# A change to a kernel

A Trainium2 kernel in raw Bass. Each change is traced through the code before it is run; then its result is given, and at the end why.

## The inputs

From the reference program:

~~~python
D_MODEL = 1024
BATCH = 1
SEQ = 1024
DEPTH = 1
PLE_DIM = 256
GRID_W = 64
H_DIFF = 4
DH_DIFF = 64
DV_DIFF = 2 * DH_DIFF
H_NA = 8
DH_NA = 64
WIN_R = 8
WIN_C = 16
N_BUCKETS = 32
MAX_DIST = 128
Q_BLOCK = 128
W_A = H_DIFF * DV_DIFF
W_B = H_NA * DH_NA
D_MIX = W_A + W_B
SPLITS = (
    2 * H_DIFF * DH_DIFF,
    2 * H_DIFF * DH_DIFF,
    W_A,
    W_A,
    W_B,
    W_B,
    W_B,
    W_B,
)
D_IN = sum(SPLITS)
EPS = 1e-6
NEG = -1e30
_first_inputs = first_inputs
_narrow_inputs = first_inputs
DEPTH_2 = 2
HEAD_DIM = 64
MIX_WIDTH = D_MODEL
N_HEADS_DIL = (MIX_WIDTH // 2) // HEAD_DIM
DIL_CONFIGS = ((128, 1), (512, 4), (2048, 16))
N_HEADS_MLA = (MIX_WIDTH // 2) // HEAD_DIM
MLA_NOPE = HEAD_DIM
MLA_ROPE = HEAD_DIM // 2
MLA_V = HEAD_DIM
Q_LORA = D_MODEL // 4
KV_LORA = D_MODEL // 8
D_FF = 4 * D_MODEL
ROPE_THETA = 10000.0
NEG_INF = -1e30
IN_SPLITS = (N_HEADS_DIL * HEAD_DIM, N_HEADS_DIL * HEAD_DIM, N_HEADS_DIL * HEAD_DIM, Q_LORA, KV_LORA, MLA_ROPE)
def setup_inputs(seed=0):
    out = dict(first_inputs(seed))
    for name, value in second_inputs(seed + 1).items():
        if name != "x":
            out[name + "_2"] = value
    return out
def setup_inputs(seed=0):
    import zlib
    import numpy as np
    out = dict(_drawn_inputs(seed))
    spreads = {}
    factors = {'b_mod_2': 8.0,
     'g_norm_mix_2': 8.0,
     'w_in_2': 2.918,
     'g_q_dil_2': 8.0,
     'g_k_dil_2': 8.0,
     'g_cq_2': 8.0,
     'w_q_up_2': 8.0,
     'g_ckv_2': 8.0,
     'w_kv_up_2': 4.89,
     'g_q_nope_2': 8.0,
     'g_q_rope_2': 8.0,
     'g_k_nope_2': 8.0,
     'g_k_rope_2': 8.0,
     'w_out_2': 2.904,
     'g_norm_mlp_2': 8.0}
    for name, (base, spread) in spreads.items():
        noise = np.random.default_rng([zlib.crc32(name.encode()), seed]).standard_normal(out[name].shape)
        drawn = base * np.exp(spread * noise) if base else spread * noise
        out[name] = jnp.asarray(drawn.astype(out[name].dtype))
    for name, factor in factors.items():
        out[name] = (out[name] * factor).astype(out[name].dtype)
    return out
~~~

## The kernel

This version passes the check below. Parts that the changes do not touch are left out, as marked.

~~~python
import math
from contextlib import ExitStack
import numpy as np
import concourse.bass as bass
from concourse import mybir
F32 = mybir.dt.float32
F32R = mybir.dt.float32r
I32 = mybir.dt.int32
ALU = mybir.AluOpType
ACT = mybir.ActivationFunctionType
AX_X = mybir.AxisListType.X
P = 128
S = 1024
D = 1024
T = S // P
KC = D // P
DEPTH_2 = 2
EPS = 1e-6
NEG = -1e30
CREDIT = 4
# ... lines 21 to 38 left out
NOPE, ROPE, DQ = 64, 32, 96
Q_LORA, KV_LORA = 256, 128
C4 = Q_LORA + KV_LORA + ROPE
D_FF = 4 * D
HID = 256
MLP_STEPS = D_FF // HID
DIL_CONFIGS = ((128, 1), (512, 4), (2048, 16))
PIECE = 1024
RAW_SLOTS, W_SLOTS = 3, 6
N_IN1, N_OUT, N_GATE = 32, 8, 10
ST_SLOTS = 3
EARLY = 4
FIRST_PIECES = N_IN1 + N_OUT + N_GATE
# ... lines 52 to 65 left out
    L, k = divmod(n - FIRST_PIECES, LAYER_PIECES)
# ... lines 67 to 69 left out
def scaled(n):
    return scaled_before(n + 1) > scaled_before(n)
# ... lines 72 to 74 left out
    L, k = divmod(n - FIRST_PIECES, LAYER_PIECES)
    return n - N_UP * L - min(max(k - N_LAT, 0), N_UP)
def t5_bucket(rel):
    half, exact = N_BUCKETS // 2, N_BUCKETS // 4
# ... lines 79 to 110 left out
def build_program(nc, A, out):
# ... lines 112 to 126 left out
    with ExitStack() as ctx:
# ... lines 128 to 131 left out
        ident = sb("ident", [P, P])
        mhalf = sb("mhalf", [P, 16])
# ... lines 134 to 143 left out
        ABC = sb("ABC", [P, DEPTH_2, 4, KC])
        BM = sb("BM", [P, DEPTH_2, 6 * KC])
# ... lines 146 to 148 left out
        SCOL = sb("SCOL", [P, DEPTH_2, 8])
        ss = sb("ss", [P, 2, 16])
        rs = sb("rs", [P, 2, 16])
# ... lines 152 to 155 left out
        ss1 = sb("ss1", [P, T])
        rs1 = sb("rs1", [P, T])
        c1 = ExitStack()
        X = sb("X", [P, T, D], c=c1)
        c1.close()
        c1 = ExitStack()
        Y = sb("Y", [P, T, D], c=c1)
# ... lines 163 to 175 left out
        XTh, XTl = sb("XTh", [P, KC, S], F32R, c2), sb("XTl", [P, KC, S], F32R, c2)
# ... lines 177 to 180 left out
        XN = sb("XN", [P, 4, D], c=c3)
        NF = sb("NF", [P, 2, 512], c=c3)
# ... lines 183 to 206 left out
        G2 = sb("G2", [P, 2, 512], c=c3)
# ... lines 208 to 210 left out
        MT = sb("MT", [P, 2, 512], c=c3)
# ... lines 212 to 245 left out
        ND = sb("ND", [P, T, DIL_KEYS], c=c2)
# ... lines 247 to 263 left out
        posf = sb("posf", [P, T], c=c2)
# ... lines 265 to 273 left out
        ps = ctx.enter_context(nc.psum_tensor("ps", [P, 8, 512], F32))
        passed = sem("passed")
        started, out_stored = sem("started"), sem("out_stored")
        done = {k: sem(f"stage_done_{k}") for k in ("sp", "act", "dve", "pool", "pe")}
# ... lines 278 to 280 left out
        def sems(stage, names):
# ... lines 282 to 289 stand in the diff
        diff_loop = sems("diff", "used full max exp tr pta ptb pv out comb sq rs")
        heads_all = sems("heads", "full max exp tr hi lo vhi vlo ot ot_copied back out")
        loads = "ld0 ld1 vld0 vld1 pos"
        AT = {"diff": {**diff_loop, **sems("diff", "ld0 ld1")}, "na": {**heads_all, **sems("na", loads + " bias")},
              "dil": {**heads_all, **sems("dil", loads + " bias qc nd0 nd1 nd2")}, "mla": {**heads_all, **sems("mla", loads)}}
# ... lines 295 to 300 stand in the diff
        loop_sems = [s for d in (diff_loop, mlp_loop) for s in d.values()]
        block = ctx.enter_context(nc.Block())
        STAGES_1 = 6
# ... lines 304 to 315 stand in the diff
                e.wait_ge(w_ready, n - RAW_SLOTS + 1)
# ... lines 317 to 330 left out
        def w_split_high(e, n, guarded=True):
# ... lines 332 to 337 left out
            e.activation(w_high(n), w_raw(n), ACT.Copy).then_inc(w_rounded, 1)
        def w_scale(e, n):
            e.wait_ge(w_loaded[n % RAW_SLOTS], 16 * (n // RAW_SLOTS) + 16)
# ... lines 341 to 347 stand in the diff
        def w_split_low(e, n):
            if scaled(n):
# ... lines 350 to 357 stand in the diff
                    w_load(who.e, n)
                if who.key == "act":
                    w_split_high(who.e, n)
                if who.key == "pool":
                    w_split_low(who.e, n)
        def ahead(first):
            return 5 if first == N_IN1 + N_OUT else EARLY
        class Plan:
            def __init__(self, first, count, spans):
                self.due, step = {}, -1
                begin = {n: a for p0, p1, a, z in spans for n in range(p0, p1)}
                released = {ring_place(n): z for p0, p1, a, z in spans for n in range(p0, p1) if up_piece(n) is None}
                for n in range(first + ahead(first), first + count):
                    step = max(min(step + 1, begin[n] - 1), step)
                    if up_piece(n) is not None:
                        step = max(step, 3)
                    if up_piece(n) is None:
                        step = max(step, released.get(ring_place(n) - W_SLOTS, 0))
                    self.due[n] = step
# ... lines 377 to 380 left out
        def dense(e, bank, xcols, cell, width, K=KC, hi=None, lo=None, first=False, last=False):
            hi, lo = hi if hi is not None else XTh, lo if lo is not None else XTl
            j = None
            for kc in range(K):
# ... lines 385 to 393 left out
                if last and kc < K - 1 and cell(kc + 1)[0] != n:
                    j.then_inc(w_used, 1)
            return j
# ... lines 397 to 498 stand in the diff
                self.s, self.L, self.kinds, self.tiles, self.plan = PJ[name], L, kinds, tiles, plan
                self.nt = len(tiles)
# ... lines 501 to 525 left out
        def proj_pe(who, pj):
            e, s, L = who.e, pj.s, pj.L
            def transposes(n):
                kd, m = pj.kinds[pj.tiles[n][0]], pj.tr[n]
# ... lines 530 to 535 stand in the diff
            for n in range(pj.nt + 2):
                if n < pj.nt:
# ... lines 538 to 543 left out
                    if n >= 4:
                        e.wait_ge(s["free"], L * pj.nt + n - 3)
                    last = t == T - 1 and not kd["needs_latents"]
                    dense(e, ps[:, n % 4, 0:kd["w"]], tok(t), kd["cell"], kd["w"], K=kd["K"], hi=kd["hi"], lo=kd["lo"],
# ... lines 548 to 557 stand in the diff
                    pj.mod.fold(e, (n - MOD_LAG - 9) // KC)
# ... lines 559 to 562 left out
        def proj_act(who, pj):
            e, s, L = who.e, pj.s, pj.L
            def high(n):
                t = pj.tiles[n][1]
                kd, m = pj.kinds[pj.tiles[n][0]], pj.tr[n]
                e.wait_ge(s["tr"], L * pj.ntr + m + 1)
                if m >= ST_SLOTS:
                    e.wait_ge(stored(s, m), L * 64 * uses(pj.ntr, m) + 64 * (m // ST_SLOTS))
                for q, (r, c0, c1) in enumerate(kd["parts"]):
                    i = e.activation(kd["hi_dst"](t, m, q), ps[0:r, 4 + m % pj.banks, c0:c1], ACT.Copy, scale=kd["scale"](q))
                i.then_inc(s["hi"], 1)
# ... lines 574 to 625 left out
            def low(n):
                t = pj.tiles[n][1]
                kd, m = pj.kinds[pj.tiles[n][0]], pj.tr[n]
                e.wait_ge(s["hi"], L * pj.ntr + m + 1)
                for q, (r, c0, c1) in enumerate(kd["parts"]):
                    j = e.scalar_tensor_tensor(kd["lo_dst"](t, m, q), ps[0:r, 4 + m % pj.banks, c0:c1], kd["scale"](q),
                                               kd["hi_dst"](t, m, q).bitcast(F32), ALU.mult, ALU.subtract)
                j.then_inc(s["lo"], 1)
# ... lines 634 to 674 left out
                e.tensor_tensor(rs[:, m % 2, 0:g1], ss[:, m % 2, 0:g1], mhalf[:, 0:g1], ALU.pow).then_inc(s["rs"], 1)
# ... lines 676 to 710 left out
        def qk_kind(dst, gain, first, by_head=False):
# ... lines 712 to 727 left out
            def __init__(self, name, L, i, heads_per, iters, run=None):
                self.s, self.L, self.i = AT[name], L, i
                self.own_heads = (L * iters + i) * heads_per
                L = L if run is None else run
                self.n = heads_per * T
                self.hp = heads_per
                self.units = (L * iters + i) * self.n
                self.heads = (L * iters + i) * heads_per
                self.own_units = self.own_heads * T
                self.heads0 = i * heads_per
# ... lines 738 to 773 left out
        def head_loaded(e, a, h, amount):
            e.wait_ge((a.s["ld0"], a.s["ld1"])[h % 2], (a.own_heads + h - h % 2) * (amount // 2) + amount)
            e.sem_inc(passed, 1)
# ... lines 777 to 784 stand in the diff
                for q in loop_sems:
                    e.sem_inc(q, CREDIT)
                e.sem_inc(started, 1)
            e.wait_ge(started, 1)
            load_x(who)
# ... lines 790 to 821 stand in the diff
                         qk_kind(KA_d, LC[:, L, 17:18], qkv0 + 4), mq_kind(L, 1, up0 + 1), v_kind("v", VA_d, qkv0 + 8),
# ... lines 823 to 828 left out
# ... lines 829 to 849 stand in the diff
# ... lines 850 to 853 left out
            if who.key == "dve":
# ... lines 855 to 865 stand in the diff
                who.e.sem_inc(passed, 1)
# ... lines 867 to 1086 left out
                def squares(u):
                    e.wait_ge(s["pv"], a.c(u + 1))
                    e.wait_ge(s["rs"], a.c(u - 1))
                    e.activation(SQ3[:], ps[:, 6 + u % 2, 0:P], ACT.Square, scale=2.0 ** -40, accum_out=ss[:, 0, u % 2:u % 2 + 1]).then_inc(s["sq"], 1)
# ... lines 1091 to 1113 left out
                    e.tensor_tensor(rs[:, 0, c], rs[:, 1, c], ss[:, 1, c], ALU.mult).then_inc(s["rs"], 1)
# ... lines 1115 to 1118 left out
            def __init__(self, kind, run, nth):
                self.kind, self.s = kind, AT[kind]
                self.u0, self.g0, self.h0 = nth * N_UNITS, nth * N_GROUPS, nth * 8
                self.run, self.own = run, run * N_UNITS
                self.PTh, self.PTl, self.VS, self.VHL, self.OT = {
                    "na": (PTnh, PTnl, VSn, VHLn, OTn), "dil": (PTdh, PTdl, VSd, VHLd, OTd),
                    "mla": (PTmh, PTml, VSm, VHLm, OTm)}[kind]
                self.loads = {"na": 7, "dil": 5, "mla": 4}[kind]
                self.v_loads = {"na": 2, "dil": 3, "mla": 1}[kind]
                self.ycol = 0 if kind == "dil" else 512
# ... lines 1129 to 1133 left out
            def __init__(self, u):
                self.g = u % T // 4
                t = u % T
                self.first = na_tiles(t)[0] - 2 * self.g
                self.flat, self.width, self.nat, self.back = 0, NA_KEYS, 0, 768
                self.keys = [(slice(NA_START[t] * GRID_W, NA_START[t] * GRID_W + 512), 0),
                             (slice(NA_START[t] * GRID_W + 512, NA_START[t] * GRID_W + NA_KEYS), 512)]
                self.rest = [(slice(512, NA_KEYS), 0)]
                self.rest_rows = P
# ... lines 1143 to 1256 left out
            def high(u):
                G, r = divmod(u, 4)
                at = band(a, u)
                if r == 0:
                    ge(e, s["ot"], a.g0 + G - 1)
                c = slice(r * P, r * P + P)
                n = len(at.rest)
                e.wait_ge(s["tr"], 2 * (a.u0 + u) + 1)
                e.activation(a.PTh[:, G % 2, at.first:at.first + 4, c], ps[:, 4 + u % 2, :].rearrange("p (k q) -> p k q", q=P),
                             ACT.Copy).then_inc(s["hi"], 1)
                e.wait_ge(s["tr"], 2 * (a.u0 + u) + 2)
                rows = slice(0, at.rest_rows)
                e.activation(a.PTh[rows, G % 2, at.first + 4:at.first + 4 + n, c],
                             ps[rows, 7, 0:n * P].rearrange("p (k q) -> p k q", q=P), ACT.Copy).then_inc(s["hi"], 1)
# ... lines 1271 to 1517 left out
            def high(u):
                G, r = divmod(u, 4)
                if r == 0:
                    ge(e, s["ot"], a.g0 + G - 1)
                for b in range(2):
                    e.wait_ge(s["tr"], 2 * (a.u0 + u) + 1 + b)
                    e.activation(a.PTh[:, G % 2, 4 * b:4 * b + 4, r * P:r * P + P],
                                 ps[:, 4 + b, :].rearrange("p (k q) -> p k q", q=P), ACT.Copy).then_inc(s["hi"], 1)
# ... lines 1526 to 1552 left out
            def low(u):
                G, r = divmod(u, 4)
                for b in range(2):
                    e.wait_ge(s["hi"], 2 * (a.u0 + u) + 1 + b)
                    at = (slice(None), G % 2, slice(4 * b, 4 * b + 4), slice(r * P, r * P + P))
                    e.tensor_tensor(a.PTl[at], ps[:, 4 + b, :].rearrange("p (k q) -> p k q", q=P),
                                    a.PTh[at].bitcast(F32), ALU.subtract).then_inc(s["lo"], 1)
# ... lines 1560 to 1609 left out
        def distance_tables(who):
# ... lines 1611 to 1633 left out
            if who.key == "act":
                e.wait_ge(s["posf"], 1)
                for t in range(T):
# ... lines 1637 to 1640 left out
                    j.then_inc(s["abs"], 1)
        def dil_attention(who, L):
            e, key, s = who.e, who.key, AT["dil"]
# ... lines 1644 to 1650 stand in the diff
            if key == "sp":
                for slot in range(2):
                    e.dma_start(KMh[NOPE:DQ, slot, :].bitcast(F32), KR_d[0]).then_inc(s["pos"], 16)
# ... lines 1654 to 1657 left out
        def out_product(who, s, L, first, gated, turned):
            e, key = who.e, who.key
            n_t = 2 * T
            if key == "sp":
# ... lines 1662 to 1665 left out
                else:
                    e.dma_start(X[:], X_d.rearrange("t p d -> p t d")).then_inc(s["ld"], 16)
                    e.wait_ge(MD[L]["gst"], 32)
# ... lines 1669 to 1680 stand in the diff
                    j, t = divmod(n, T)
# ... lines 1682 to 1685 left out
                    dense(e, ps[:, n % 8, :], tok(t), in_cell(first + 4 * j, 2, 512), 512, first=(t == 0),
                          last=(t == T - 1)).then_inc(s["full"], 1)
                    if n in (0, 1):
# ... lines 1689 to 1694 stand in the diff
                for n in range(n_t):
# ... lines 1696 to 1698 left out
                    if gated is None:
                        e.tensor_tensor(X[:, t, c], ps[:, n % 8, :], X[:, t, c], ALU.add).then_inc(s["upd"], 1)
# ... lines 1701 to 1707 stand in the diff
                for k in range(2):
# ... lines 1709 to 1715 left out
            if key == "pool":
                for k in range(2):
                    e.wait_ge(s["th"], k + 1)
                    e.tensor_tensor(PLl[:, k, :], PR[:], PLh[:, k, :].bitcast(F32), ALU.subtract).then_inc(s["add"], 1)
# ... lines 1720 to 1732 stand in the diff
                    p0 = first + 5 * j
# ... lines 1734 to 1740 left out
                    dense(e, ps[:, 2 * (n % 4) + 1, :], tok(t), in_cell(p0 + 4, 2, 512), 512, K=2, hi=PLh, lo=PLl,
                          first=(t == 0)).then_inc(s["full"], 1)
                    if n in (0, 1):
# ... lines 1744 to 1757 stand in the diff
                    c = slice(j * 512, j * 512 + 512)
                    e.wait_ge(s["th"], 2 + n + 1)
                    e.drain()
                    e.tensor_scalar(G2[:, 1, :], G2[:, 0, :], 0.5, 0.5, ALU.mult, ALU.add)
# ... lines 1762 to 1768 stand in the diff
            def loaded(self, i):
                return self.s[f"ld{i % self.slots}"]
            def load(self, e, i):
                v, kc = divmod(i, KC)
# ... lines 1773 to 1776 left out
            def add(self, e, i):
                v, kc = divmod(i, KC)
                e.wait_ge(self.loaded(i), 16 * (i // self.slots) + 16)
                to, w, c = self.sums[:, v % 2, :], self.weights[:, i % self.slots, :], cact[:, kc:kc + 1]
# ... lines 1781 to 1858 left out
        def mkv_kind(L, half, piece):
# ... lines 1860 to 1865 left out
            return dict(kind="mkv", w=512, K=1, cell=lambda kc: (piece, 512 * half), hi=CKh, lo=CKl, needs_latents=True,
                        groups=[(0, 4, NOPE, 0)], step=128, nsum=4, eps=3, tr=[(P * b, 64) for b in range(4)],
# ... lines 1868 to 1876 left out
        def mlp_step(who, L, n0, step, turned):
            e, key, s = who.e, who.key, ML
# ... lines 1879 to 1885 stand in the diff
                        for n in (n0 + 4 + 2 * half, n0 + 5 + 2 * half):
# ... lines 1887 to 1902 left out
            if key == "pe":
                for half in range(2):
                    if mod and half == 1 and step >= 2 and step % 2 == 0 and step <= 12:
# ... lines 1906 to 1913 stand in the diff
                            e.wait_ge(w_ready, n0 + et + 1)
                        e.wait_ge(s["hf"], hs + k - 3)
                        bank = ps[:, k, :]
                        for kc in range(KC):
# ... lines 1918 to 1920 left out
                            xl = XTl[:, kc, half * 512:half * 512 + 512]
                            e.matmul(bank, w, xh, start=(kc == 0), stop=False)
# ... lines 1923 to 1928 stand in the diff
                    for q in range(8):
# ... lines 1930 to 1932 left out
                        bank = ps[:, 4 + (step * 16 + k) % (3 if mod else 4), :]
                        tq = slice((t % 4) * P, (t % 4) * P + P)
                        for et in range(2):
                            w = w_high(n0 + 2 + et)[:, col * 512:col * 512 + 512]
                            l = w_low(n0 + 2 + et)[:, col * 512:col * 512 + 512]
                            e.matmul(bank, Hh[:, half, et, tq], w, start=(et == 0), stop=False)
# ... lines 1939 to 1944 stand in the diff
# ... lines 1945 to 1952 left out
                for k in range(16):
                    t, col = divmod(k, 2)
                    cs = slice(col * 512, col * 512 + 512)
                    e.wait_ge(s["yfull"], ys + k + 1)
# ... lines 1957 to 1962 stand in the diff
# ... lines 1963 to 1968 left out
                    e.activation(Hh[:, half, et, :], QFm(k), ACT.Copy).then_inc(s["hh"], 1)
# ... lines 1970 to 1975 stand in the diff
                    e.wait_ge(s["hh"], hs + k + 1)
# ... lines 1977 to 1985 stand in the diff
            run(Eng(e, "sp"))
# ... lines 1987 to 2000 left out
        part = w[k0 * P:(k0 + k) * P, c0:c0 + c]
        part = part.reshape(k, P, -1).transpose(1, 0, 2).reshape(P, -1)
# ... lines 2003 to 2013 left out
    for L in range(DEPTH_2):
# ... lines 2015 to 2025 left out
def cols(a):
    return a.reshape(-1, P).T
# ... lines 2028 to 2062 left out
~~~

## The check

Each version is built for the chip and then run in the instruction-level simulator with its race detector on. The run must end, and the outputs must be finite and agree with the reference within bounds. A version can fail by a data race, a semaphore race, a deadlock, NaN or inf, wrong values, a read of memory that it has not written, or a refusal by the build. The simulator fills memory that was never written with NaN and refuses most reads of bytes that still belong to an earlier tile. The race detector takes semaphore waits and drains, with what follows from them, as order. Queue order serves between TensorE's matmuls and transposes, except in the row-tile case below; on another engine it does not order a compute instruction's write after an earlier compute instruction's read, whatever the distance. It also counts as data races, when nothing orders them, two engines on one PSUM bank and 32-partition quadrant, reads included; two matmuls from different row tiles of one tiling mode into one bank and quadrant; and two Pool instructions in which different Q7 cores both read or both write the same 16 partitions, the cores being counted from each operand's start partition. A wait on an engine's compute instruction covers its earlier compute instructions. Most reads of SBUF or PSUM bytes last written under another tensor's name are refused, padding included.

## Change 1, to the kernel above

~~~diff
--- before.py
+++ after.py
@@ -282,8 +282,7 @@
             return {n: sem(f"{stage}_{n}") for n in names.split()}
         PRE = sems("pre", "ld t5 t5v t5st tpst bst pos castp")
         TURN = sems("turn", "full hi lo")
-        NORM = sems("norm", "sq rs xn full f hi lo")
-        DT = sems("dist", "pos posf abs nd st0 st1")
+        NORM = sems("norm", "sq rs xn full f hi lo final")
         x_loaded, x_saved = sem("x_loaded"), sem("x_saved")
         proj_names = "full free sq sqf ss rs qn tr hi lo v vs0 vs1 vs2 vs3 st0 st1 st2"
         PJ = {n: sems(n, proj_names) for n in ("pj1", "pj2")}
@@ -295,6 +294,7 @@
         out_names = sems("out", "full upd")
         OU = {"out1": {**out_names, **sems("out1", "ld")}, "out2": {**out_names, **sems("out2", "ld")},
               "gate": sems("gate", "ld full upd th add")}
+        DT = {**sems("dist", "posf abs nd st0 st1"), "pos": AT["dil"]["pos"]}
         MD = [sems(f"mod{L}", ("ld0 ld1 ld2 ", "ld0 ld1 ")[L] + "taken acc full kept gst") for L in range(DEPTH_2)]
         mlp_loop = sems("mlp", "hfull hr hf hh hl yfull yt")
         ML = mlp_loop
@@ -304,12 +304,13 @@
         STAGES_L = 5
         class Eng:
             def __init__(self, e, key):
-                self.e, self.key = e, key
-            def barrier(self, k):
+                self.e, self.key, self.passed = e, key, 0
+            def barrier(self):
+                self.passed += 1
                 self.e.drain().then_inc(done[self.key], 1)
                 for o in done:
                     if o != self.key:
-                        self.e.wait_ge(done[o], k)
+                        self.e.wait_ge(done[o], self.passed)
                         self.e.sem_inc(passed, 1)
         def w_load(e, n):
             if n >= RAW_SLOTS:
@@ -341,7 +342,7 @@
             e.tensor_tensor(RAW[:, n % RAW_SLOTS, :], RAW[:, n % RAW_SLOTS, :], GT[:], ALU.mult).then_inc(w_scaled, 1)
         def gate_row(who, L):
             if who.key == "sp":
-                who.e.wait_ge(MD[L]["gst"], 32)
+                who.e.wait_ge(OU["out2"]["upd"], 2 * T * (2 + L))
                 who.e.dma_start(GT[:], GT_d[L, 1:2, :].to_broadcast([P, D])).then_inc(gate_loaded, 16)
             if who.key == "pool":
                 who.e.wait_ge(gate_loaded, 16 * L + 16)
@@ -350,8 +351,8 @@
                 e.drain()
             e.wait_ge(w_rounded, n + 1)
             e.tensor_tensor(w_low(n), w_raw(n), w_high(n).bitcast(F32), ALU.subtract).then_inc(w_ready, 1)
-        def early(who, first):
-            for n in range(first, first + ahead(first)):
+        def early(who, first, skip=0, until=None):
+            for n in range(first + skip, first + (ahead(first) if until is None else until)):
                 if who.key == "pool" and scaled(n):
                     w_scale(who.e, n)
                 if who.key == "sp":
@@ -397,102 +398,130 @@
         tok = lambda t: slice(t * P, t * P + P)
         def by_class(ap):
             return ap.rearrange("p (a r) -> p r a", r=4)
-        def nt(who, s, L, src, norm, first, cols=None, classes=0):
+        def nt(who, s, L, src, norm, first, cols=None, classes=0, led=None):
             e = who.e
             n_g = 2 * KC
-            if who.key == "sp":
-                early(who, first)
-            if who.key == "pool" and not norm:
+            turned = Turned(s, L, src, norm)
+            if norm:
+                nm = led if led is not None else Normed(L, src, cols, None)
+                if led is None:
+                    if who.key == "sp":
+                        early(who, first)
+                    if who.key == "act":
+                        nm.squares(e, 0)
+                        early(who, first)
+                        nm.high(e, 0, KC)
+                    if who.key == "pool":
+                        nm.roots(e, 0)
+                        early(who, first)
+                        nm.low(e, 0, KC)
+                    if who.key == "dve":
+                        nm.scale(e, 0)
+                        nm.shift(e, 0, KC)
+                    if who.key == "pe":
+                        turned.groups(e, 0, KC)
+                if who.key == "act":
+                    nm.squares(e, 1)
+                    nm.high(e, KC, n_g)
+                if who.key == "pool":
+                    nm.roots(e, 1)
+                    nm.low(e, KC, n_g)
+                if who.key == "dve":
+                    nm.scale(e, 1)
+                    nm.shift(e, KC, n_g)
+                if who.key == "pe":
+                    turned.ready(e, 0)
+                return turned
+            if who.key in ("sp", "pool"):
                 early(who, first)
             if who.key == "act":
-                if norm:
-                    for t in range(T):
-                        if t:
-                            e.drain()
-                        i = e.activation(XN[:, 0, :], src[:, t, :], ACT.Square, accum_out=ss1[:, t:t + 1])
-                    i.then_inc(s["sq"], 1)
-                    early(who, first)
                 for n in range(n_g):
                     g, kc = divmod(n, KC)
-                    if n == KC and not norm:
+                    if n == KC:
                         early(who, first)
-                    if norm:
-                        e.wait_ge(s["f"], L * n_g + n + 1)
-                        e.activation(XTh[:, kc, g * 512:g * 512 + 512], NF[:, n % 2, :], ACT.Copy).then_inc(s["hi"], 1)
-                    else:
-                        e.wait_ge(s["full"], L * n_g + n + 1)
-                        to, got = XTh[:, kc, g * 512:g * 512 + 512], ps[:, turn_bank(n), :]
-                        if kc < classes:
-                            to, got = by_class(to), got.rearrange("p (r a) -> p r a", r=4)
-                        e.activation(to, got, ACT.Copy).then_inc(s["hi"], 1)
-            if who.key == "pool" and norm:
-                e.wait_ge(s["sq"], L + 1)
-                e.sem_inc(passed, 1)
-                e.tensor_scalar(ss1[:], ss1[:], 1.0 / D, EPS, ALU.mult, ALU.add)
-                e.drain()
-                e.tensor_tensor(rs1[:], ss1[:], mhalf[:, 0:T], ALU.pow).then_inc(s["rs"], 1)
-                early(who, first)
+                    e.wait_ge(s["full"], L * n_g + n + 1)
+                    to, got = XTh[:, kc, g * 512:g * 512 + 512], ps[:, turned.bank(n), :]
+                    if kc < classes:
+                        to, got = by_class(to), got.rearrange("p (r a) -> p r a", r=4)
+                    e.activation(to, got, ACT.Copy).then_inc(s["hi"], 1)
+            if who.key == "dve":
                 for n in range(n_g):
                     g, kc = divmod(n, KC)
                     e.wait_ge(s["hi"], L * n_g + n + 1)
-                    e.sem_inc(passed, 1)
                     dst = slice(g * 512, g * 512 + 512)
-                    e.tensor_tensor(XTl[:, kc, dst], NF[:, n % 2, :], XTh[:, kc, dst].bitcast(F32),
-                                    ALU.subtract).then_inc(s["lo"], 1)
-            if who.key == "dve":
-                if norm:
-                    e.wait_ge(s["rs"], L + 1)
-                for g in range(2):
-                    if norm:
-                        if g:
-                            e.wait_ge(s["full"], L * n_g + KC)
-                        for t in range(4):
-                            e.tensor_scalar(XN[:, t, :], src[:, 4 * g + t, :], rs1[:, 4 * g + t:4 * g + t + 1], None,
-                                            ALU.mult).then_inc(s["xn"], 1)
-                    for kc in range(KC):
-                        n = g * KC + kc
-                        e.wait_ge(s["full"], L * n_g + n + 1)
-                        if norm:
-                            if n >= 2:
-                                e.wait_ge(s["lo"], L * n_g + n - 1)
-                            sc, sh = cols(kc)
-                            e.tensor_scalar(NF[:, n % 2, :], ps[:, turn_bank(n), :], sc, sh, ALU.mult,
-                                            ALU.add if sh is not None else ALU.bypass).then_inc(s["f"], 1)
-                        else:
-                            e.wait_ge(s["hi"], L * n_g + n + 1)
-                            dst = slice(g * 512, g * 512 + 512)
-                            to, got, high = XTl[:, kc, dst], ps[:, turn_bank(n), :], XTh[:, kc, dst].bitcast(F32)
-                            if kc < classes:
-                                to, got, high = by_class(to), got.rearrange("p (r a) -> p r a", r=4), by_class(high)
-                            e.tensor_tensor(to, got, high, ALU.subtract).then_inc(s["lo"], 1)
-            turned = Turned(s, L, src, norm)
+                    to, got, high = XTl[:, kc, dst], ps[:, turned.bank(n), :], XTh[:, kc, dst].bitcast(F32)
+                    if kc < classes:
+                        to, got, high = by_class(to), got.rearrange("p (r a) -> p r a", r=4), by_class(high)
+                    e.tensor_tensor(to, got, high, ALU.subtract).then_inc(s["lo"], 1)
             if who.key == "pe":
                 turned.groups(e, 0, KC)
                 turned.ready(e, 0)
             return turned
-        def turn_bank(n):
-            return n if n < 8 else 4 + n % 4
+        class Normed:
+            def __init__(self, L, src, cols, final):
+                self.s, self.L, self.src, self.cols, self.final = NORM, L, src, cols, final
+                self.n0, self.t0 = 2 * KC * L, T * L
+                self.turned = Turned(NORM, L, src, True)
+            def squares(self, e, g):
+                if g:
+                    e.wait_ge(self.s["full"], self.n0 + KC)
+                for t in range(4 * g, 4 * g + 4):
+                    if self.final is not None:
+                        e.wait_ge(*self.final(t))
+                    i = e.activation(XN[:, t % 4, :], self.src[:, t, :], ACT.Square, accum_out=ss1[:, t:t + 1])
+                i.then_inc(self.s["sq"], 1)
+            def roots(self, e, g):
+                c = slice(4 * g, 4 * g + 4)
+                e.wait_ge(self.s["sq"], 2 * self.L + g + 1)
+                e.tensor_scalar(ss1[:, c], ss1[:, c], 1.0 / D, EPS, ALU.mult, ALU.add)
+                e.drain()
+                e.tensor_tensor(rs1[:, c], ss1[:, c], mhalf[:, 0:4], ALU.pow).then_inc(self.s["rs"], 1)
+            def scale(self, e, g):
+                e.wait_ge(self.s["rs"], 2 * self.L + g + 1)
+                for t in range(4 * g, 4 * g + 4):
+                    e.tensor_scalar(XN[:, t % 4, :], self.src[:, t, :], rs1[:, t:t + 1], None, ALU.mult).then_inc(self.s["xn"], 1)
+            def shift(self, e, first, end):
+                for n in range(first, end):
+                    e.wait_ge(self.s["full"], self.n0 + n + 1)
+                    if n >= 2:
+                        e.wait_ge(self.s["lo"], self.n0 + n - 1)
+                    sc, sh = self.cols(n % KC)
+                    e.tensor_scalar(NF[:, n % 2, :], ps[:, self.turned.bank(n), :], sc, sh, ALU.mult,
+                                    ALU.add if sh is not None else ALU.bypass).then_inc(self.s["f"], 1)
+            def high(self, e, first, end):
+                for n in range(first, end):
+                    g, kc = divmod(n, KC)
+                    e.wait_ge(self.s["f"], self.n0 + n + 1)
+                    e.activation(XTh[:, kc, g * 512:g * 512 + 512], NF[:, n % 2, :], ACT.Copy).then_inc(self.s["hi"], 1)
+            def low(self, e, first, end):
+                for n in range(first, end):
+                    g, kc = divmod(n, KC)
+                    dst = slice(g * 512, g * 512 + 512)
+                    e.wait_ge(self.s["hi"], self.n0 + n + 1)
+                    e.tensor_tensor(XTl[:, kc, dst], NF[:, n % 2, :], XTh[:, kc, dst].bitcast(F32), ALU.subtract).then_inc(self.s["lo"], 1)
         class Turned:
             def __init__(self, s, L, src, norm):
                 self.s, self.src, self.norm = s, src, norm
                 self.n0, self.t0 = 2 * KC * L, T * L
+            def bank(self, n):
+                return n % 4 if n < 8 and self.norm else n if n < 8 else 4 + n % 4
             def groups(self, e, first, end):
                 for n in range(first, end):
                     g, kc = divmod(n, KC)
                     if self.norm and kc == 0:
                         e.wait_ge(self.s["xn"], self.t0 + 4 * g + 4)
-                    if n >= 8:
-                        e.wait_ge(self.s["f"] if self.norm else self.s["lo"], self.n0 + n - 3)
+                    if n >= 8 and not self.norm:
+                        e.wait_ge(self.s["lo"], self.n0 + n - 3)
+                    if n % 8 >= 4 and self.norm:
+                        e.wait_ge(self.s["f"], self.n0 + n - 3)
                     for t in range(4):
                         c = slice(kc * P, kc * P + P)
                         x = XN[:, t, c] if self.norm else self.src[:, 4 * g + t, c]
-                        i = e.transpose(ps[:, turn_bank(n), t * P:t * P + P], x, ident[:])
+                        i = e.transpose(ps[:, self.bank(n), t * P:t * P + P], x, ident[:])
                     i.then_inc(self.s["full"], 1)
             def ready(self, e, g):
                 e.wait_ge(self.s["hi"], self.n0 + KC * (g + 1))
                 e.wait_ge(self.s["lo"], self.n0 + KC * (g + 1))
-            def evicted(self, e):
-                e.wait_ge(self.s["f"], self.n0 + 2 * KC)
         class Proj:
             def __init__(self, name, L, kinds, tiles, plan, rounds, turned):
                 self.turned = turned
@@ -530,6 +559,8 @@
                 e.wait_ge(s["qn"], L * pj.ntr + m + 1)
                 if m >= pj.banks:
                     e.wait_ge(s["lo"], L * pj.ntr + m - pj.banks + 1)
+                if m < 4:
+                    e.wait_ge(pj.turned.s["f"], pj.turned.n0 + 2 * KC - 3 + m)
                 for b, (src0, w) in enumerate(kd["tr"]):
                     i = e.transpose(ps[0:w, 4 + m % pj.banks, b * P:b * P + P], QN[:, m % 3, src0:src0 + w], ident[:])
                 i.then_inc(s["tr"], 1)
@@ -548,10 +579,8 @@
                           first=(t == 0), last=last).then_inc(s["full"], 1)
                     if last:
                         e.drain().then_inc(w_used, 1)
-                if n in (0, 1):
-                    pj.turned.groups(e, KC + 4 * n, KC + 4 * n + 4)
-                if n == 2:
-                    pj.turned.evicted(e)
+                if n in (1, 2):
+                    pj.turned.groups(e, KC + 4 * n - 4, KC + 4 * n)
                 if n - 2 in pj.tr:
                     transposes(n - 2)
                 if pj.mod and n >= MOD_LAG + 9 and (n - MOD_LAG - 9) % KC == 0 and (n - MOD_LAG - 9) // KC < 6:
@@ -777,8 +806,8 @@
         def head_free(e, a, h):
             e.wait_ge(a.s["used"], a.heads + h - 1 + CREDIT)
             e.sem_inc(passed, 1)
-        def barrier(who, k):
-            who.barrier(k)
+        def barrier(who):
+            who.barrier()
         def run(who):
             e, key = who.e, who.key
             if key == "dve":
@@ -790,32 +819,33 @@
             prepare(who)
             if key in ("act", "dve"):
                 e.wait_ge(x_loaded, 16)
-            barrier(who, 1)
+            barrier(who)
             turned = nt(who, NORM, 0, X, True, 0, lambda kc: (BC[:, kc:kc + 1], None))
             kinds = [qk_kind(QA_d, SCOL[:, 0, 0:1], 0), qk_kind(KA_d, BC[:, 9:10], 4), v_kind("v", VA_d, 8), v_kind("z", ZA_d, 12),
                      qk_kind(QB_d, SCOL[:, 0, 1:2], 16), qk_kind(KB_d, BC[:, 11:12], 20), v_kind("v", VB_d, 24), v_kind("z", ZB_d, 28)]
             spans = [(4 * j, 4 * j + 4, 8 * j, 8 * j + 7) for j in range(8)]
             proj(who, Proj("pj1", 0, kinds, [(j, t) for j in range(8) for t in range(T)], Plan(0, N_IN1, spans),
                            [1] * (8 * T), turned))
-            barrier(who, 2)
+            barrier(who)
             diff_attention(who)
-            barrier(who, 3)
+            barrier(who)
             na_attention(who)
-            barrier(who, 4)
+            barrier(who)
             turned = nt(who, TURN, 0, Y, False, N_IN1)
             out_product(who, OU["out1"], 0, N_IN1, None, turned)
             distance_tables(who)
-            barrier(who, 5)
+            barrier(who)
             ple_load(who)
             turned = nt(who, TURN, 1, X, False, N_IN1 + N_OUT)
             gate(who, turned)
-            barrier(who, 6)
             for L in range(DEPTH_2):
-                b = STAGES_1 + L * STAGES_L
                 first = FIRST_PIECES + L * LAYER_PIECES
                 out0 = first + N_IN2
                 mlp0 = out0 + N_OUT
-                turned = nt(who, NORM, 1 + 2 * L, X, True, first, lambda kc: (ABC[:, L, 0, kc:kc + 1], ABC[:, L, 1, kc:kc + 1]))
+                if L == 0:
+                    if key in ("sp", "act", "pool"):
+                        early(who, first, 1)
+                turned = nt(who, NORM, 1 + 2 * L, X, True, first, led=norm_of(1 + 2 * L))
                 save_x(who, L)
                 up0, qkv0 = first + N_LAT, first + N_LAT + N_UP
                 kinds = [lat_kind(L, first), qk_kind(QA_d, SCOL[:, L, 2:3], qkv0, True), mq_kind(L, 0, up0),
@@ -829,21 +859,27 @@
                 spans = [(n, n + count, order.index((j, 0)), order.index((j, T - 1))) for j, n, count in pieces]
                 proj(who, Proj("pj2", L, kinds, order, Plan(first, N_IN2, spans),
                                [1] * T + [2] * (2 * T) + [3] * T, turned))
-                barrier(who, b + 1)
+                barrier(who)
                 dil_attention(who, L)
-                barrier(who, b + 2)
+                barrier(who)
                 mla_attention(who, L)
-                barrier(who, b + 3)
+                barrier(who)
                 turned = nt(who, TURN, 2 + L, Y, False, out0, classes=4)
                 out_product(who, OU["out2"], L, out0, L, turned)
-                barrier(who, b + 4)
-                gate_row(who, L)
-                turned = nt(who, NORM, 2 + 2 * L, X, True, mlp0, lambda kc: (ABC[:, L, 2, kc:kc + 1], ABC[:, L, 3, kc:kc + 1]))
+                if key == "sp":
+                    gate_row(who, L)
+                    early(who, mlp0, 2)
+                turned = nt(who, NORM, 2 + 2 * L, X, True, mlp0, led=norm_of(2 + 2 * L))
+                if key == "pool":
+                    gate_row(who, L)
+                if key in ("act", "pool"):
+                    early(who, mlp0, 2)
                 mlp(who, L, mlp0, turned)
-                barrier(who, b + 5)
             if key == "sp":
-                e.dma_start(out.rearrange("(t p) d -> p t d", p=P), X[:]).then_inc(out_stored, 16)
-                e.wait_ge(out_stored, 16)
+                for t in range(T):
+                    e.wait_ge(ML["yt"], CREDIT + 2 * 16 * MLP_STEPS - 16 + 2 * t + 2)
+                    e.dma_start(out[t * P:t * P + P, :], X[:, t, :]).then_inc(out_stored, 16)
+                e.wait_ge(out_stored, 16 * T)
         def proj(who, pj):
             if who.key == "sp":
                 proj_sp(who, pj)
@@ -855,11 +891,20 @@
                 proj_dve(who, pj)
             if who.key == "pe":
                 proj_pe(who, pj)
+        def norm_of(stage):
+            L, part = divmod(stage - 1, 2)
+            cols = lambda kc: (ABC[:, L, 2 * part, kc:kc + 1], ABC[:, L, 2 * part + 1, kc:kc + 1])
+            done = (0, 1, None, 2)[stage - 1 if stage < 4 else 3]
+            if stage == 3:
+                last = CREDIT + 16 * MLP_STEPS - 16
+                return Normed(stage, X, cols, lambda t: (ML["yt"], last + 2 * t + 2))
+            return Normed(stage, X, cols, lambda t: (NORM["final"], done * T + t + 1))
         def load_x(who):
             if who.key == "sp":
                 who.e.dma_start(X[:], A["x"].rearrange("(t p) d -> p t d", p=P)).then_inc(x_loaded, 16)
         def save_x(who, L):
             if who.key == "sp":
+                who.e.wait_ge(*norm_of(1 + 2 * L).final(T - 1))
                 who.e.dma_start(X_d.rearrange("t p d -> p t d"), X[:]).then_inc(x_saved, 16)
             if who.key in ("sp", "dve"):
                 who.e.wait_ge(x_saved, L * 16 + 16)
@@ -1644,7 +1689,7 @@
             if key == "sp":
                 e.dma_start(LM[:], A["logstep"]).then_inc(s["pos"], 16)
             if key == "pool":
-                e.wait_ge(s["pos"], L * 16 + 16)
+                e.wait_ge(s["pos"], L * 16 + 64)
             band_heads(who, Heads("dil", L, 1 + 2 * L))
         def mla_attention(who, L):
             e, key, s = who.e, who.key, AT["mla"]
@@ -1669,12 +1714,23 @@
                     e.dma_start(GT[:], GT_d[L, 0:1, :].to_broadcast([P, D])).then_inc(s["ld"], 16)
                 for n in range(first + EARLY, first + N_OUT):
                     w_load(e, n)
+            nm = norm_of(2 + 2 * L) if gated is not None else None
             if key == "act":
                 for n in range(first + EARLY, first + N_OUT):
                     w_split_high(e, n)
+                if nm is not None:
+                    early(who, first + N_OUT, 0, 2)
+                    nm.squares(e, 0)
+                    nm.high(e, 0, KC)
             if key == "pool":
                 for n in range(first + EARLY, first + N_OUT):
                     w_split_low(e, n)
+                if nm is not None:
+                    early(who, first + N_OUT, 0, 2)
+                    nm.roots(e, 0)
+                    nm.low(e, 0, KC)
+            if key == "sp" and nm is not None:
+                early(who, first + N_OUT, 0, 2)
             if key == "pe":
                 L = L if gated is None else 1 + L
                 for n in range(n_t):
@@ -1689,6 +1745,10 @@
                         turned.groups(e, KC + 4 * n, KC + 4 * n + 4)
                     if t == T - 1:
                         e.drain().then_inc(w_used, 1)
+                    if nm is not None and n == 13:
+                        e.wait_ge(s["upd"], L * n_t + 12)
+                    if nm is not None and n in (13, 14):
+                        nm.turned.groups(e, 4 * n - 52, 4 * n - 48)
             if key == "dve":
                 e.wait_ge(s["ld"], 16 if gated is None else L * 32 + 32)
                 L = L if gated is None else 1 + L
@@ -1701,7 +1761,13 @@
                     else:
                         e.tensor_tensor(MT[:, n % 2, :], ps[:, n % 8, :], GT[:, c], ALU.mult).then_inc(s["upd"], 1)
                         e.drain()
-                        e.tensor_tensor(X[:, t, c], MT[:, n % 2, :], X[:, t, c], ALU.add)
+                        i = e.tensor_tensor(X[:, t, c], MT[:, n % 2, :], X[:, t, c], ALU.add)
+                        if j == 1:
+                            i.then_inc(NORM["final"], 1)
+                        if n == 12:
+                            nm.scale(e, 0)
+                        if n in (13, 14):
+                            nm.shift(e, 4 * n - 52, 4 * n - 48)
         def ple_load(who):
             e, key, s = who.e, who.key, OU["gate"]
             if key == "sp":
@@ -1720,13 +1786,18 @@
         def gate(who, turned):
             e, key, s = who.e, who.key, OU["gate"]
             first = N_IN1 + N_OUT
+            nm = norm_of(1)
             plan = Plan(first, N_GATE, [(first + 5 * j, first + 5 * j + 5, T * j, T * j + T - 1) for j in range(2)])
             if key == "sp":
                 for n in range(first + ahead(first), first + N_GATE):
                     w_load(e, n)
+                early(who, FIRST_PIECES, 0, 1)
             if key == "pool":
                 for n in range(first + ahead(first), first + N_GATE):
                     w_split_low(e, n)
+                early(who, FIRST_PIECES, 0, 1)
+                nm.roots(e, 0)
+                nm.low(e, 0, KC)
             if key == "pe":
                 for n in range(2 * T):
                     j, t = divmod(n, T)
@@ -1744,14 +1815,25 @@
                         turned.groups(e, KC + 4 * n, KC + 4 * n + 4)
                     if t == T - 1:
                         e.drain().then_inc(w_used, 1)
+                    if n == 14:
+                        e.wait_ge(s["upd"], 14)
+                    if n >= 14:
+                        nm.turned.groups(e, 4 * n - 56, 4 * n - 52)
             if key == "act":
                 for n in range(2 * T):
+                    if n == 12:
+                        early(who, FIRST_PIECES, 0, 1)
+                    if n == 14:
+                        nm.squares(e, 0)
+                    if n == 15:
+                        nm.high(e, 0, 4)
                     for piece in plan.splits(n):
                         w_split_high(e, piece)
                     e.wait_ge(s["full"], n + 1)
                     if n >= 1:
                         e.wait_ge(s["upd"], n)
                     e.activation(G2[:, 0, :], ps[:, 2 * (n % 4), :], ACT.Tanh, scale=0.5).then_inc(s["th"], 1)
+                nm.high(e, 4, KC)
             if key == "dve":
                 for n in range(2 * T):
                     j, t = divmod(n, T)
@@ -1762,7 +1844,14 @@
                     e.drain()
                     e.tensor_tensor(G2[:, 1, :], ps[:, 2 * (n % 4) + 1, :], G2[:, 1, :], ALU.mult).then_inc(s["upd"], 1)
                     e.drain()
-                    e.tensor_tensor(X[:, t, c], G2[:, 1, :], X[:, t, c], ALU.add)
+                    i = e.tensor_tensor(X[:, t, c], G2[:, 1, :], X[:, t, c], ALU.add)
+                    if j == 1:
+                        i.then_inc(NORM["final"], 1)
+                    if n == 13:
+                        nm.scale(e, 0)
+                    if n == 14:
+                        nm.shift(e, 0, 4)
+                nm.shift(e, 4, KC)
         class Mod:
             def __init__(self, L, weights, sums, slots, bank):
                 self.L, self.s, self.weights, self.sums, self.slots, self.bank = L, MD[L], weights, sums, slots, bank
@@ -1879,7 +1968,9 @@
             hs = L * (4 * MLP_STEPS) + step * 4 + CREDIT
             ys = L * (16 * MLP_STEPS) + step * 16 + CREDIT
             mod = Mod(1, WM2, MA2, MOD_SLOTS_2, 7) if L == 0 else None
-            more = step < MLP_STEPS - 1
+            last = step == MLP_STEPS - 1
+            more = not last or L == 0
+            nm = norm_of(3) if last and L == 0 else None
             if key == "sp":
                 for half in range(2):
                     if more:
@@ -1906,8 +1997,6 @@
                         mod.fold(e, step // 2 - 1)
                     for et in range(2):
                         k = half * 2 + et
-                        if step == 0 and half == 0:
-                            turned.groups(e, KC + 4 * et, KC + 4 * et + 4)
                         if step == 0 and k == 2:
                             turned.ready(e, 1)
                         if half == 0:
@@ -1923,6 +2012,8 @@
                             e.matmul(bank, w, xl, start=False, stop=False)
                             j = e.matmul(bank, l, xh, start=False, stop=(kc == KC - 1))
                         j.then_inc(s["hfull"], 1)
+                        if step == 0 and half == 0:
+                            turned.groups(e, KC + 4 * et, KC + 4 * et + 4)
                 e.wait_ge(w_ready, n0 + 4)
                 for half in range(2):
                     e.wait_ge(s["hl"], hs + 2 * half + 2)
@@ -1939,6 +2030,8 @@
                             e.matmul(bank, Hl[:, half, et, tq], w, start=False, stop=False)
                             j = e.matmul(bank, Hh[:, half, et, tq], l, start=False, stop=(et == 1))
                         j.then_inc(s["yfull"], 1)
+                        if nm is not None and k in (13, 15):
+                            nm.turned.groups(e, 2 * k - 26, 2 * k - 22)
             if key == "dve":
                 def hidden(k):
                     half, et = divmod(k, 2)
@@ -1957,6 +2050,12 @@
                     e.tensor_tensor(X[:, t, cs], ps[:, 4 + (step * 16 + k) % (3 if mod else 4), :], X[:, t, cs], ALU.add).then_inc(s["yt"], 1)
                     if mod and k % 4 == 3 and 4 * step < N_MOD:
                         mod.add(e, 4 * step + k // 4)
+                    if nm is not None and k == 11:
+                        nm.scale(e, 0)
+                    if nm is not None and k == 14:
+                        nm.shift(e, 0, 4)
+                if nm is not None:
+                    nm.shift(e, 4, KC)
             if key == "act":
                 for k in range(4):
                     half, et = divmod(k, 2)
@@ -1970,6 +2069,9 @@
                 if more:
                     for n in (n0 + 6, n0 + 7):
                         w_split_high(e, n, guarded=False)
+                if nm is not None:
+                    nm.squares(e, 0)
+                    nm.high(e, 0, KC)
             if key == "pool":
                 for k in range(4):
                     half, et = divmod(k, 2)
@@ -1977,9 +2079,13 @@
                     e.tensor_tensor(Hl[:, half, et, :], QFm(k), Hh[:, half, et, :].bitcast(F32), ALU.subtract).then_inc(s["hl"], 1)
                 if more:
                     for n in (n0 + 6, n0 + 7):
-                        w_scale(e, n)
+                        if scaled(n):
+                            w_scale(e, n)
                     for n in (n0 + 6, n0 + 7):
                         w_split_low(e, n)
+                if nm is not None:
+                    nm.roots(e, 0)
+                    nm.low(e, 0, KC)
         QFm = lambda k: MT[:, k % 2, :]
         @block.sync
         def _(e):
~~~

### Trace

1. Hunks in order:
- Semaphores: `NORM["final"]` is added, and `DT["pos"]` becomes `AT["dil"]["pos"]`.
- `Eng.barrier` counts for itself.
- `gate_row` waits on `upd`. `early` gains `skip` and `until`.
- `nt` is split into `Normed` (`XN`, `NF`, `ss1`, `rs1`) and `Turned.bank` (banks 0-3, then 4-7).
- In `proj_pe`, groups move to n=1,2 and the first four transposes gain an `f` wait.
- `run` drops barrier 6, the one before each MLP and the one after it. Output is stored tile by tile.
- `norm_of` is added, and `save_x` waits on `final`.
- The dil `pos` target becomes `L*16+64`.
- `out_product`, `gate` and the last `mlp_step` of layer 0 each start the first half of the next norm.

2. Semaphore total. One name leaves (`DT` pos) and one arrives (`final`), so the count is unchanged.

3. Shared `pos`. The old target L*16+16 becomes L*16+64, which needs 48 from `distance_tables`. Those DMAs are in lines left out. The layer 0 `LM` load adds 16 and layer 1 adds 16 more, so the step of 16 per L is right. A barrier stands between the tables and the first `LM` load. The base of 48 cannot be checked.

4. Barriers. Every engine calls the same sequence, so `passed` matches across engines: five before the layers and three in each layer.

5. `gate_row`. `out_names` is shared: out1 gives 16 `upd`, and out2 brings it to 32 and then 48. `2 * T * (2 + L)` gives 32 and 48. The last reader of the old `GT` is the MULT that carries `upd`, so the overwrite is ordered. The `gst` wait still stands earlier on the SP queue in `out_product`.

6. `final` counts. Gate gives 8 (j=1), out2 L0 gives 8, and out2 L1 gives 8. `done` is 0 for stage 1, 1 for stage 2 and 2 for stage 4. Stage 3 uses `yt`: 4+256-16+2t+2, and at t=7 that is 260, exactly the total after layer 0. The store waits for 4+512-16+2t+2, which is 516 at t=7, again the total.

7. Weight ring of 6. For `mlp0` and `mlp0+1` the old occupants are out0+2 and out0+3, freed through `w_used` at n=7. `mlp0+2` needs out0+4, freed at n=15, and `early(who, mlp0, 2)` comes after the product code. For gate, FIRST_PIECES needs gate piece 4, freed at n=7; piece 5 is freed at n=15, so exactly one goes early. The threshold formula in `w_split_high` is left out.
RAW: loading mlp0+3 needs a `w_ready` count of mlp0+1, that is piece mlp0 split, which Pool produces inside `out_product`.

8. Layer 0's last MLP step with `more` true loads n0+4..n0+7, the next layer's first four pieces. `w_scale` is guarded by `scaled(n)`. Piece n0+6 takes n0's slot, as in mid steps. Later pieces first+7 and first+8 take w2 slots n0+2 and n0+3. ACT reaches their splits only after `high(KC, n_g)`, whose `f` waits need PE groups issued after all y matmuls. Ordered.

9. Gate, possible cycle? ACT n=14 runs `squares(0)`, which needs `final` 4 (DVE n=11). Pool roots follow. DVE after n=13 runs `scale(0)`. PE after n=14 waits `upd` 14 and `xn`, then fills banks 0-3. The waited products used pairs 0,1 and 2,3 (n=12,13), so the banks are free. ACT issues tanh 14, and DVE n=14 then shifts 0..3. ACT `high(0,4)` precedes tanh 15 and needs only those shifts, while Pool `low` feeds `lo` back. PE n=15 uses banks 6,7, then groups 4..7 wait `f` n-3. DVE `shift(4,KC)` and ACT `high(4,KC)` follow. No cycle.

10. `XTh` overwrite in gate: columns 0..511 are read by products n=8..11. `high(0)` waits `f`, which waits `full` from PE transposes after n=14. TensorE matmuls complete in program order, so the reads are over. In `out_product` the groups follow n=13. In the MLP last step y uses `Hh`, not `XTh`.

11. `out_product`. PE n=13 waits `upd` L*16+12, covering n=8..11 in banks 0..3. `scale(0)` at DVE n=12 waits `rs`, which follows `sq` and `final` of tile 3, so its same-engine read of X is ordered. DVE n=13 shifts 0..3 after PE's group at 13, and n=14 shifts 4..7 after PE's at 14. DVE reads banks 0-3 while PE writes 6,7: no collision. `MT` rewritten by `hidden` in the MLP: `scale(1)` waits `rs`, which follows `final` of tile 7, the last add reading `MT`. Closed.

12. Layer 0 last MLP step. y banks are 4-6 (`% 3`), groups take 0-3, and those h banks were read before `hl` hs+4, on which PE waited. DVE `scale(0)` at k=11 needs only `yt` for tiles 0-3. PE after k=13 waits `xn`, after k=15 it waits `f`, and DVE k=14 shifts 0..3. PE k=15 needs at most `yt` of k=12, already given. No cycle.

13. Banks in the second half. Groups 8..11 use banks 4..7 and `xn` t0+8 covers every earlier DVE reader. Groups 12..15 wait `f` n-3. In MLP step 0 they come after h into banks 0 and 1, and `ready(1)` precedes y in banks 4-6 (4-7 in layer 1). In `proj_pe`, transposes m=0..3 into banks 4.. wait `f` n0+13+m, which covers the bank's last read. Tile 0 in bank 0 follows `ready(e, 0)`. The mod bank is last folded at step 12, long past.

14. `proj_pe` order. ACT sits in `high(8..15)` until PE n=1,2. Those tiles need only early pieces and no `free` (n>=4), and transposes(0) come after group 15. No cycle.

15. Buffer reuse on `NF`, `XN`, `ss1`, `rs1`. `shift(0)` has no `lo` wait, but `rs` is incremented by Pool after the previous stage's `low`, and `sq` by ACT after its `high`; both readers are covered. `squares(1)` waits `full` n0+8, so transposes have read `XN`. `squares` now writes four distinct `XN` slots, so the dropped drain is not needed. `ss1` and `rs1` are touched in quarter columns ordered by `sq`, `rs` and `xn`.

16. X lies under Y (`c1.close()`). `save_x` waits for the last tile's `final`, and Y is next written behind the wait on `x_saved` and a barrier. Within the norm, X is only read.

17. Does `XN` or `NF` share bytes with `G2`, `PR` or `MT`? The `c3` openings between those lines are left out. No printed line shows a clash. `ABC` for layer 1 is read by `shift` in the last MLP step; its final write is in lines left out, though the folds end at step 12.

18. Every printed cross-stage chain closes. The riskiest new access is `nm.high` writing `XTh` columns 0..511 while the old product still runs, closed by `self.s["f"]` behind `full` from transposes queued after product 11. What remains open is unseen layout and the 48 in `pos`. The forecast is a pass.

Verdict before the run: it passes the check (chance of passing: 72 in 100).

### Result

The version passed the check. It also gave the right result on a Trainium2 chip.

## Why change 1 passed

A near version failed with a data race:

~~~text
RaceCondition: Single-core race (core 0)
READ(X) without proper synchronization with prior op WRITE(X) which is DVE instruction #3756, but this READ is only synchronized with DVE instructions through #3755. The current op is SDMA packets on HWDGE queue of SP (qSPDynamicHW) engines 0,1,2,3,4,5,6,7,8,9,10,11,12,13,14,15 (#1153 on engine 0).
Prior Instruction I-16564 : DVE TensorTensor wait:S[mlp_yfull]>=481 out=[dt.float32@X_set+6144:[[8192, 128], [1, 512]]] in=[dt.float32@ps_set+2048:[[4096, 128], [1, 512]], dt.float32@X_set+6144:[[8192, 128], [1, 512]]] op=AluOpType.add  update:S[mlp_yt]++1
[cut]
~~~

From that version to this one:

~~~diff
--- before.py
+++ after.py
@@ -877,6 +877,8 @@
                 mlp(who, L, mlp0, turned)
             if key == "sp":
-                e.dma_start(out.rearrange("(t p) d -> p t d", p=P), X[:]).then_inc(out_stored, 16)
-                e.wait_ge(out_stored, 16)
+                for t in range(T):
+                    e.wait_ge(ML["yt"], CREDIT + 2 * 16 * MLP_STEPS - 16 + 2 * t + 2)
+                    e.dma_start(out[t * P:t * P + P, :], X[:, t, :]).then_inc(out_stored, 16)
+                e.wait_ge(out_stored, 16 * T)
         def proj(who, pj):
             if who.key == "sp":
~~~

Change 1 drops the barrier after each MLP, so the final store of `X` has only its own waits to order it. It could break most easily there.

`e.wait_ge(ML["yt"], CREDIT + 2 * 16 * MLP_STEPS - 16 + 2 * t + 2)` keeps it right. `MLP_STEPS` is 16, so tile 0 waits for 502 and tile 7 for 516. `yt` starts at `CREDIT` = 4 and gains 256 per layer, so it stands at 500 before the last step, and each tile adds two. Each store thus follows the second half-row add of its own tile.

The near version kept the single `e.dma_start(out.rearrange(...), X[:])` with no wait. Its message names SP's read of `X` and the DVE add at `X_set+6144`, which is tile 6, column half 0. The wait `mlp_yfull>=481` is 256+208+4+13: layer 1, step 13, `k` 12. SP was ordered only with earlier DVE work, so that add and, likely, all later ones were open.

The deciding rule comes from the check and the message: a DMA read needs a semaphore path from another engine's write. The Trainium skill says the issuing sequencer does the waiting, so with no wait of its own the DMA is held back only by SP's earlier waits, which here reach DVE instruction #3755.

The trace in hindsight. The forecast was right. Step 6 decided it: it recounted the store's target as 516, "again the total", though it did not say that this wait replaces the dropped last barrier.

Step 15 is false in "`ss1` and `rs1` are touched in quarter columns": `slice(4 * g, 4 * g + 4)` of `T` = 8 columns is a half. Its conclusion stands, since the two halves are disjoint.

Steps 3 and 17 rested on left-out lines: the 48 increments of `pos` from the distance tables, and the layout of `XN`, `NF`, `G2`, `PR` and `MT`. Step 7 left the threshold in `w_split_high` open. The pass settles these for the simulator, and the correct chip result shows no harm in that run.

To carry over. When a change removes the last barrier before an output DMA, check that the store waits on the semaphore of the final write of each tile it reads, and recompute that target with starting credit and all layers included.
